# A change to a kernel

A Trainium2 kernel in raw Bass. Each change is traced through the code before it is run; then its result is given, and at the end why.

## The inputs

From the reference program:

~~~python
D_MODEL = 2048
BATCH = 1
SEQ = 256
DEPTH = 1
GRID_W = 64
D_MIX = D_MODEL
NH_A = 4
DH_A = D_MIX // 2 // NH_A
W_A = NH_A * DH_A
NH_B = 8
DH_B = (D_MIX - W_A) // NH_B
W_B = NH_B * DH_B
CHUNK = 64
WIN_ROWS_MAX = 8
WIN_COLS = 16
D_FF = ((8 * D_MODEL // 3 + 255) // 256) * 256
CONV_W = 3
N_MOD = 6
N_GATES = 4 * NH_A
IN_SIZES = (W_A, W_A, W_A, W_A, N_GATES, W_B, W_B, W_B)
IN_COLS = sum(IN_SIZES)
IN_SPLITS = tuple(int(s) for s in np.cumsum(IN_SIZES)[:-1])
EPS = 1e-6
DEPTH_2 = 2
N_MIXERS = 2
N_A = (DEPTH_2 + N_MIXERS - 1) // N_MIXERS
N_B = DEPTH_2 // N_MIXERS
NORM_EPS = 1e-6
SGU_BLOCK = 128
SGU_WIDTH = 2 * D_MODEL
SGU_GROUPS = 16
SGU_GROUP_DIM = SGU_WIDTH // SGU_GROUPS
MLA_HEADS = 16
Q_LORA_RANK = 448
KV_LORA_RANK = 512
QK_NOPE_DIM = 128
QK_ROPE_DIM = 64
V_HEAD_DIM = 128
MLA_WIDTH = MLA_HEADS * V_HEAD_DIM
ROPE_THETA = 10000.0
Q_BLOCK = 128
_drawn_inputs = setup_inputs
def setup_inputs(seed=0):
    out = dict(first_inputs(seed))
    for name, value in second_inputs(seed + 1).items():
        if name != "x":
            out[name + "_2"] = value
    return out
def setup_inputs(seed=0):
    import zlib
    import numpy as np
    out = dict(_drawn_inputs(seed))
    spreads = {}
    factors = {'g_norm1': 8.0,
     'g_head_a': 8.0,
     'rpb': 8.0,
     'g_norm2': 8.0,
     'conv_b': 8.0,
     'ada_b_2': 3.246,
     'post_g_2': 2.752,
     'sgu_norm_g_2': 6.012,
     'sgu_b_s_2': 5.077,
     'mla_q_norm_g_2': 8.0,
     'mla_kv_norm_g_2': 3.817}
    for name, (base, spread) in spreads.items():
        noise = np.random.default_rng([zlib.crc32(name.encode()), seed]).standard_normal(out[name].shape)
        drawn = base * np.exp(spread * noise) if base else spread * noise
        out[name] = __import__('jax').numpy.asarray(drawn.astype(out[name].dtype))
    for name, factor in factors.items():
        out[name] = (out[name] * factor).astype(out[name].dtype)
    return out
~~~

## The kernel

This version passes the check below. Parts that the changes do not touch are left out, as marked.

~~~python
from contextlib import ExitStack
import concourse.bass as bass
import numpy as np
from concourse import mybir
F32 = mybir.dt.float32
F32R = mybir.dt.float32r
ALU = mybir.AluOpType
ACT = mybir.ActivationFunctionType
AX = mybir.AxisListType
P = 128
D = 2048
KC = D // P
T = 256
TT = T // P
WCOLS = 512
PIECE = 2048
SLOTS = 4
HSLOTS = 3
# ... lines 19 to 32 left out
MH, NOPE, ROPE, VD = 16, 128, 64, 128
QR, KVR = 448, 512
HEADW = NOPE + 2 * ROPE + NOPE + VD
# ... lines 36 to 38 left out
GROW = 36
GPAD = KC * GROW + P - GROW
COLUMNS = {"ka": (8, 1), "qa": (8, 1), "oa": (8, 1), "qb": (8, 1), "kb": (8, 1), "w_out": (16, 1),
           "w_up0": (2 * FH, 1), "w_down0": (16, 2), "w_up1": (2 * FH, 1), "w_down1": (16, 2), "sgu_u": (SC, 1),
           "sgu_z": (SC, 1), "sgu_out": (16, 2), "lat": (8, 1), "mla_z": (16, 1), "mla_out": (16, 1)}
TOKENS = {"va": 2, "vb": 2, "sgu_v": 8}
HALVED = ["ka", "qa", "qb", "kb", "oa", "w_up0", "w_up1", "sgu_u", "sgu_z", "sgu_out", "lat", "mla_z", "mla_out"]
W_IN = ["ka", "qa", "va", "qb", "kb", "vb", "oa"]
STAGES = W_IN + ["w_out", "w_up0", "w_down0", "w_up1", "w_down1", "sgu_v", "sgu_u", "sgu_z", "sgu_out", "lat", "mla_z",
                 "heads", "mla_out"]
NPIECES, NUSES, PBASE, UBASE, HBASE, TBASE, _q, _u, _h, _t = {}, {}, {}, {}, {}, {}, 0, 0, 0, 0
for _name in STAGES:
    PBASE[_name], UBASE[_name], HBASE[_name], TBASE[_name] = _q, _u, _h, _t
    if _name in COLUMNS:
        NPIECES[_name], NUSES[_name] = COLUMNS[_name][0] * COLUMNS[_name][1], COLUMNS[_name][0]
# ... lines 54 to 64 left out
UNITS = 4
# ... lines 66 to 83 left out
for _name, _cols in [("c", KC), ("c2", KC), ("bias", 12 * KC), ("g1", KC), ("ghead", 8), ("g2", KC),
                     ("conv", FC * 4), ("gfinal", KC), ("pre", 2 * KC), ("post", 2 * KC), ("gsgu", SC),
                     ("gq", 4), ("gkv", 4), ("bi", 1), ("bf", 1)]:
    PCOL[_name] = _n
    _n += _cols
# ... lines 89 to 95 stand in the diff
           ("qb", 4): ("scores", 1), ("qb", 6): ("mix", 1), ("kb", 0): ("norm", 1),
           ("kb", 1): ("scores", 2), ("kb", 3): ("mix", 2), ("kb", 5): ("norm", 2),
           ("kb", 6): ("scores", 3), ("vb", 0): ("mix", 3), ("vb", 2): ("norm", 3)}
B_WAVES = {("vb", 3): 0, ("vb", 4): 1, ("vb", 5): 2, ("vb", 7): 3, ("oa", 0): 4, ("oa", 1): 5, ("oa", 2): 6, ("oa", 3): 7,
           ("oa", 4): 8, ("oa", 5): 9}
# ... lines 101 to 106 left out
    def link(self, ins):
        ins.then_inc(self.sem, 1)
        self.count += 1
        self.eng.wait_ge(self.sem, self.count)
def build(nc, a):
    with ExitStack() as ctx:
# ... lines 113 to 121 left out
        def sem(name):
            return ctx.enter_context(nc.semaphore(name))
# ... lines 124 to 127 left out
        raw = sb("raw", [P, SLOTS, PIECE])
        w_lo = at_("w_lo", [P, SLOTS, PIECE], o_raw, F32R)
        w_hi = sb("w_hi", [P, HSLOTS, PIECE], F32R)
# ... lines 131 to 137 left out
        ones = sb("ones", [P, P])
        rstd = sb("rstd", [P, T])
        o_ssq = cursor[0]
        ssq = sb("ssq", [P, 2, T])
        sqt = sb("sqt", [P, 2, T])
# ... lines 143 to 176 left out
        hb = sqt
# ... lines 178 to 181 left out
        ssqg = work("ssqg", [P, 2, T], 12288)
        sqtg = work("sqtg", [P, 2, T], 12800)
# ... lines 184 to 190 left out
        pre_bufs = [nt[:, 0:2, :], nt[:, 2:4, :], ssq[:, :, :], sqt[:, :, :]]
# ... lines 192 to 203 left out
        hd = [work(f"hd{j}", [P, 1408], o) for j, o in enumerate((0, 6144, 13568, 14976))]
# ... lines 205 to 207 left out
        pr = [b[:, 1024:1408] for b in hd]
        pt = [work(f"pt{j}", [P, 384], o) for j, o in enumerate((1408, 7552))] + \
             [at_(f"pt{j}", [P, 384], o_nt + 384 * (j - 2)) for j in (2, 3)]
        pm = [ctx.enter_context(nc.psum_tensor(f"pm{b}", [P, 512], F32)) for b in range(2)]
        px = [ctx.enter_context(nc.psum_tensor(f"px{b}", [P, 512], F32)) for b in range(4)]
# ... lines 213 to 218 stand in the diff
        x_in = sem("x_in")
        mix_const_in = sem("mix_const_in")
        wmask_in = sem("wmask_in")
        bias_in = sem("bias_in")
        mla_const_in = sem("mla_const_in")
        hi_ready = sem("hi_ready")
        lo_ready = sem("lo_ready")
        piece_done = sem("piece_done")
# ... lines 227 to 234 left out
        sq_ready = sem("sq_ready")
        sq_added = sem("sq_added")
# ... lines 237 to 239 left out
        ms_ready = sem("ms_ready")
# ... lines 241 to 244 left out
        h_ready = sem("h_ready")
# ... lines 246 to 248 left out
        dve_step = sem("dve_step")
# ... lines 250 to 289 left out
        sqg_ready = sem("sqg_ready")
        sqg_added = sem("sqg_added")
# ... lines 292 to 322 left out
        o_ready = sem("o_ready")
        out_done = sem("out_done")
        slot_full = [sem(f"slot_full{s}") for s in range(SLOTS)]
# ... lines 326 to 328 left out
        bank_free = [sem(f"bank_free{b}") for b in range(3)]
# ... lines 330 to 342 left out
        def halves(ap, n=2):
            return ap.rearrange("p (a b) -> p a b", a=n)
        def whole(ap):
            return ap.bitcast(F32)
        def both(ap):
            return lambda c: (ap[:, c, :], ap[:, c, 0:T])
        def piece(stage, j):
            return PBASE[stage] + j
# ... lines 351 to 365 left out
        def _(sp):
# ... lines 367 to 379 left out
            for q, (stage, j) in enumerate(STAGE_OF):
                if q >= SLOTS:
                    sp.wait_ge(piece_done, q - SLOTS + 1)
                src = a["w_in"][q] if stage in W_IN else a[stage][j]
                sp.dma_start(raw[:, q % SLOTS, 0:elems(q)], src).then_inc(slot_full[q % SLOTS], 16)
# ... lines 385 to 397 left out
        def _(pe):
            def sums(q):
                for u in SUM_AT.get(q, ()):
                    pe.wait_ge(ada_used, u * APIECES + APIECES)
                    pe.wait_ge(unit_taken, u)
                    for c in range(UCOLS // P):
                        mm = pe.matmul(pv[:, c:c + 1], acc[:, u % 2, c * P:(c + 1) * P], ones[:, 0:1], start=True, stop=True)
                    mm.then_inc(unit_summed, 1)
            def columns(stage, c, src, need=None, late=None, order=None):
                n = UBASE[stage] + c
                dst, kc, parts = ring[n % 3], 0, COLUMNS[stage][1]
                if n >= 3:
                    pe.wait_ge(bank_free[n % 3], n // 3)
                for part in range(parts):
                    q = piece(stage, c * parts + part)
                    count = elems(q) // P
                    sums(q)
                    if late is not None:
                        late()
                    pe.wait_ge(lo_ready, q + 1)
                    wh, wl = (halves(w[:, s, 0:count * P], count) for w, s in ((w_hi, q % HSLOTS), (w_lo, q % SLOTS)))
                    for n_, k in enumerate(order or range(count)):
                        if need is not None and kc % 4 == 0:
                            need(kc // 4)
                        hl, hi = src(kc - n_ + k)
                        last = part == parts - 1 and n_ == count - 1
                        pe.matmul(dst[:, :], wh[:, k, :], hl, start=(kc == 0), stop=False, skip_group_check=True)
# ... lines 425 to 437 stand in the diff
                        dst = ring[(n + tt) % 3]
                        if part == 0 and n + tt >= 3:
# ... lines 440 to 445 stand in the diff
                            mm = pe.matmul(dst[:, :], h_lo, wh[:, k, :], start=False, stop=(kc == KC - 1), skip_group_check=True)
                        if part == 3 and tt == 0:
                            mm.then_inc(tokens_0, 1)
                    mm.then_inc(piece_done, 1)
                    if after is not None:
                        after(4 * blk + part)
            def sum_first(u):
                pe.wait_ge(ada_used, u * APIECES + APIECES)
                if u:
                    pe.wait_ge(unit_taken, u)
                for c in range(UCOLS // P):
# ... lines 457 to 481 stand in the diff
            pe.wait_ge(ident_in, 16)
            pe.wait_ge(gw_lo_ready, 1)
            for kc in range(KC):
                pe.wait_ge(h_ready, kc + 1)
                h_hi, h_lo = h[:, kc, 0:T], h[:, kc, T:2 * T]
                for g in range(2):
                    dst, cols = px[0][:, g * T:(g + 1) * T], slice(kc * GROW, kc * GROW + P)
                    pe.matmul(dst, gw_hi[:, g, cols], h_hi, start=(kc + g == 0), stop=False, skip_group_check=True)
                    pe.matmul(dst, gw_hi[:, g, cols], h_lo, start=False, stop=False, skip_group_check=True)
                    mm = pe.matmul(dst, gw_lo[:, g, cols], h_hi, start=False, stop=(kc == KC - 1), skip_group_check=True)
            mm.then_inc(gate_ps, 1)
            def a_head_scores(hd_):
# ... lines 494 to 499 left out
                for sc in range(TT):
                    for dc in range(2):
                        pe.matmul(px[0][:, sc * T:(sc + 1) * T], ka[:, 2 * hd_ + dc, sc * P:(sc + 1) * P],
                                  qa[:, 2 * hd_ + dc, :], start=(dc == 0), stop=(dc == 1))
                for d in range(2):
                    r = hd_ + 32 * d
                    mm = pe.matmul(px[1 + d][:, :], ident[0:GROW, r:r + 1].to_broadcast([GROW, P]), neg_rows[0:GROW, :],
                                   start=True, stop=True)
                mm.then_inc(a_scores, 1)
            def a_head_mix(hd_):
# ... lines 510 to 515 left out
                for d in range(2):
                    for sc in range(TT):
                        pe.matmul(px[3][:, d * T:(d + 1) * T], ones[:, :], decay[:, d, sc * T:(sc + 1) * T],
                                  start=(sc == 0), stop=(sc == 1))
                    for ec in range(2):
                        for sc in range(TT):
                            mm = pe.matmul(px[1 + d][:, ec * T:(ec + 1) * T],
# ... lines 523 to 525 left out
            def a_head_norm(hd_):
                pe.wait_ge(a_sq, hd_ + 1)
                for ec in range(2):
                    mm = pe.matmul(px[3][:, 0:T], ones[:, :], hb[:, ec, :], start=(ec == 0), stop=(ec == 1))
                mm.then_inc(a_ss, 1)
            def b_wave(w):
                if 0 <= w - 1 < NH_B:
                    hd_ = w - 1
                    pe.wait_ge(b_probs, hd_ + 1)
                    for sc in range(TT):
                        for tt in range(TT):
                            mm = pe.transpose(px[hd_ % 4][:, sc * T + tt * P:sc * T + (tt + 1) * P],
                                              s_b[hd_ % 2][:, tt, sc * P:(sc + 1) * P], ident[:, :])
                    mm.then_inc(b_pt, 1)
                if 0 <= w - 2:
# ... lines 541 to 546 left out
                    for sc in range(TT):
                        mm = pe.matmul(px[hd_ % 4][:, 0:T], vb[:, sc, hd_ * DH_B:(hd_ + 1) * DH_B], pt_b[hd_ % 2][:, sc, :],
                                       start=(sc == 0), stop=(sc == 1))
                    mm.then_inc(b_num, 1)
                if w < NH_B:
# ... lines 552 to 557 left out
                    for tt in range(TT):
                        mm = pe.matmul(px[w % 4][:, tt * T:(tt + 1) * T], qb[:, w, tt * P:(tt + 1) * P], kb[:, w, :],
                                       start=True, stop=True)
                    mm.then_inc(b_scores, 1)
            def mixed(kc):
                return both(hx)(kc - 8) if 8 <= kc < 14 else both(h)(kc)
            def w_in_after(part, j):
                if (part, j) == ("ka", 7):
                    pe.wait_ge(rows_ready, 1)
                    for sc in range(TT):
                        mm = pe.transpose(px[1][:, sc * GROW:(sc + 1) * GROW], gates[0:GROW, 5, sc * P:(sc + 1) * P],
                                          ident[0:GROW, 0:GROW])
                    mm.then_inc(bcol_ps, 1)
                if (part, j) in A_STEPS:
                    step, k = A_STEPS[part, j]
                    {"scores": a_head_scores, "mix": a_head_mix, "norm": a_head_norm}[step](k)
                if (part, j) in B_WAVES:
                    b_wave(B_WAVES[part, j])
            for part in W_IN:
# ... lines 577 to 579 left out
                else:
                    for c in range(8):
                        columns(part, c, both(h))
                        w_in_after(part, c)
            for c in range(KC):
                columns("w_out", c, mixed, (lambda g: pe.wait_ge(mix_ready, 2 * (g + 1))) if c == 0 else None,
                        order=[*range(8, KC), *range(8)] if c == 0 else None)
# ... lines 587 to 598 stand in the diff
                s, r = g // 2 % 2, g % 2
                if g == 0:
                    pe.wait_ge(v_normed, 2)
                    pe.wait_ge(mix_zeroed, 1)
                if r == 0:
# ... lines 604 to 606 left out
                for c in range(2):
                    for n in range(TT):
                        mm = pe.matmul(px[g % 4][:, c * T + n * P:c * T + (n + 1) * P],
# ... lines 610 to 612 left out
            for c in range(SC):
                columns("sgu_u", c, both(h))
                if c >= SC - GROUPS:
                    mix_group(c - (SC - GROUPS))
            stage_columns("sgu_z")
            for c in range(KC):
                columns("sgu_out", c, both(y), (lambda g: pe.wait_ge(y_lo_ready, 4 * (g + 1))) if c == 0 else None)
            sum_squares("post0")
            pe.wait_ge(ms_ready, SUMS["post0"])
# ... lines 622 to 628 stand in the diff
            def latent_squares():
                pe.wait_ge(lat_sq, 2)
                for c in range(4):
                    mm = pe.matmul(px[2][:, 0:T], ones[:, :], lsq[:, c, :], start=(c == 0), stop=(c == 3))
                mm.then_inc(ss_ready, 1)
                for c in range(4, 8):
                    rows = slice(0, P) if c < 7 else slice(64, P)
                    mm = pe.matmul(px[2][:, T:2 * T], ones[rows, :], lsq[rows, c, :], start=(c == 4), stop=(c == 7))
                mm.then_inc(ss_ready, 1)
            def rotated_key():
                pe.wait_ge(mla_const_in, 16)
                pe.wait_ge(vm_taken, GROUPS)
                pe.matmul(px[1][:, 0:T], rot, lat[0:ROPE, 7, :], start=True, stop=True).then_inc(kr_rot, 1)
            def doubled_key():
                pe.wait_ge(kr_ready, 1)
                pe.matmul(px[1][:, T:2 * T], twice, kr1, start=True, stop=True).then_inc(kr_twice, 1)
            for c in range(MH):
                columns("mla_z", c, both(h), late={2: latent_squares, 9: rotated_key, 14: doubled_key}.get(c))
# ... lines 647 to 654 left out
            bank_a = [pm[0], pm[1], ps, pv]
            def head_step(i, step):
                for st, hn, j in head_stages(i, step):
                    A, B = bank_a[j], px[j]
                    if st == 0:
                        q = piece("heads", hn)
                        pe.wait_ge(head_free[j], i + 1)
                        pe.wait_ge(lo_ready, q + 1)
                        wh, wl = (halves(w[:, s, 0:4 * HEADW], 4) for w, s in ((w_hi, q % HSLOTS), (w_lo, q % SLOTS)))
                        for kc in range(4):
                            first, last = kc == 0, kc == 3
                            for dst, lo, c in ((A[:, 0:T], 0, 4 + kc), (A[:, T:2 * T], NOPE, 4 + kc),
                                               (B[:, 0:T], NOPE + 2 * ROPE, kc)):
                                cols = slice(lo, lo + P)
                                pe.matmul(dst, wh[:, kc, cols], lat_hl[:, c, 0:T], start=(first and lo != NOPE), stop=False,
                                          skip_group_check=True)
                                pe.matmul(dst, wh[:, kc, cols], lat_hl[:, c, T:2 * T], start=False, stop=False, skip_group_check=True)
                                pe.matmul(dst, wl[:, kc, cols], lat_hl[:, c, 0:T], start=False, stop=last, skip_group_check=True)
                            for tt in range(TT):
                                dst, vc = B[:, T + tt * P:T + (tt + 1) * P], slice(HEADW - VD, HEADW)
                                l_hi, l_lo = lat_hl[:, kc, tt * P:(tt + 1) * P], lat_hl[:, kc, T + tt * P:T + (tt + 1) * P]
                                pe.matmul(dst, l_hi, wh[:, kc, vc], start=False, stop=False, skip_group_check=True)
                                pe.matmul(dst, l_hi, wl[:, kc, vc], start=False, stop=False, skip_group_check=True)
                                mm = pe.matmul(dst, l_lo, wh[:, kc, vc], start=False, stop=last, skip_group_check=True)
                        mm.then_inc(piece_done, 1)
# ... lines 680 to 694 left out
                    else:
                        pe.wait_ge(m_ptsb, hn + 1)
                        pe.matmul(A[:, 0:T], kv[j][:, T:T + P], pt[j][:, 0:T], start=True, stop=False, skip_group_check=True)
                        pe.matmul(A[:, P:T], kv[j][:, T + P:2 * T], pt[j][:, T:T + P], start=False, stop=True,
                                  skip_group_check=True).then_inc(m_num, 1)
            for i in range(MH // BODY + 1):
                for j in range(BODY):
# ... lines 702 to 708 stand in the diff
            chain = Chain(act, act_step)
            def split(q):
                if q >= HSLOTS:
                    act.wait_ge(piece_done, q - HSLOTS + 1)
                n = elems(q)
                act.wait_ge(slot_full[q % SLOTS], (q // SLOTS + 1) * 16)
                act.activation(w_hi[:, q % HSLOTS, 0:n], raw[:, q % SLOTS, 0:n], ACT.Copy).then_inc(hi_ready, 1)
# ... lines 716 to 718 left out
            def begin(stage, j=0):
                q = piece(stage, j)
# ... lines 721 to 723 left out
                    if p + ASLOTS < 12 * UNITS * APIECES:
                        load_ada(p + ASLOTS)
            def first_half(stage, c, dst, src=None):
                act.wait_ge(piece_done, done(stage, c))
                act.activation(dst, bank(stage, c)[:, 0:T], ACT.Copy).then_inc(half_out, 1)
# ... lines 729 to 737 stand in the diff
                act.activation(rstd[:, :], rstd[:, :], ACT.Sqrt).then_inc(std_ready, 1)
            def modulate(norm, shift):
                k = H_NORMS.index(norm)
                for kc in range(KC):
                    act.wait_ge(xn_ready, k * KC + kc + 1)
# ... lines 743 to 748 left out
            for p in range(PAIRS):
                if p >= 4:
                    act.wait_ge(x_sq_taken, p - 3)
                act.activation(pre_bufs[p % 4], x[:, 2 * p:2 * p + 2, :], ACT.Square).then_inc(x_sq, 1)
# ... lines 753 to 764 left out
            def a_head_scores(hd_):
                for d in range(2):
# ... lines 767 to 771 left out
                    act.activation(expm[:, d, :], px[1 + d][:, T:2 * T], ACT.Exp).then_inc(a_exp, 1)
# ... lines 773 to 775 left out
            def gate_out(lo, hi):
                summed("oa", hi - 1)
                act.activation(oa[:, lo:hi, :], oa[:, lo:hi, :], ACT.Sigmoid).then_inc(oa_gated, hi - lo)
            def b_wave(w):
                if 0 <= w - 1 < NH_B:
# ... lines 781 to 784 left out
                    act.activation(flat(pt_b[hd_ % 2][:, :, :]), px[hd_ % 4][:, :], ACT.Copy).then_inc(b_ptsb, 1)
                if 0 <= w - 2:
                    act.wait_ge(b_num, w - 1)
                    act.activation(ob[:, w - 2, :], px[(w - 2) % 4][:, 0:T], ACT.Copy).then_inc(b_out, 1)
# ... lines 789 to 795 left out
            def mix_high(dst, src, c):
                act.activation(dst, src[:, c:c + 2, :], ACT.Copy).then_inc(mix_hi, 1)
            w_in_dst = {"ka": ka, "qa": qa, "va": va, "oa": oa, "qb": qb, "kb": kb, "vb": vb}
            for part, j in W_IN_PIECES:
                dst = w_in_dst[part]
# ... lines 801 to 811 left out
                if part in TOKENS:
                    if j % 4 == 3:
                        blk = j // 4
                        for tt in range(TT):
                            if tt == 0:
                                act.wait_ge(tokens_0, TBASE[part] + blk + 1)
                            else:
                                act.wait_ge(piece_done, piece(part, j + 1))
# ... lines 820 to 851 left out
            def final_squares(p):
                pair_squares("w_down1", "final", p, x_pair(p))
                if p:
                    act.wait_ge(sqg_added, p)
                for j in range(2):
                    sg = act.activation(sqtg[:, j, :], x[:, 2 * p + j, :], ACT.Square, scale=pcol("gfinal", 2 * p + j))
                sg.then_inc(sqg_ready, 1)
            for half in range(2):
                up, down = f"w_up{half}", f"w_down{half}"
# ... lines 861 to 886 left out
            for blk in range(TOKENS["sgu_v"]):
                for j in range(4):
                    begin("sgu_v", 4 * blk + j)
                for tt in range(TT):
                    if tt == 0:
                        act.wait_ge(tokens_0, TBASE["sgu_v"] + blk + 1)
                    else:
                        act.wait_ge(piece_done, piece("sgu_v", 4 * blk + 4))
                    act.activation(v_sgu[:, tt, blk * WCOLS:(blk + 1) * WCOLS], bank("sgu_v", TT * blk + tt)[:, :], ACT.Gelu,
                                   accum_out=stat[:, tt, blk:blk + 1]).then_inc(freed("sgu_v", TT * blk + tt)[0], 1)
            act.wait_ge(h_ready, 3 * KC)
# ... lines 898 to 959 left out
            for p in range(PAIRS):
# ... lines 961 to 963 left out
                act.activation(pre_bufs[p % 4], x[:, 2 * p:2 * p + 2, :], ACT.Square).then_inc(pre_sq, 1)
# ... lines 965 to 974 left out
            for c in range(MH):
# ... lines 976 to 986 left out
                if c == 14:
                    act.wait_ge(kr_twice, 1)
                    act.activation(kro[:, :], px[1][:, T:2 * T], ACT.Copy).then_inc(kro_ready, 1)
# ... lines 990 to 994 left out
            def head_step(i, step):
                for st, hn, j in head_stages(i, step):
                    A, B = [pm[0], pm[1], ps, pv][j], px[j]
                    if st == 0:
                        begin("heads", hn)
                        act.wait_ge(piece_done, piece("heads", hn + 1))
# ... lines 1001 to 1027 left out
        def _(dve):
            chain = Chain(dve, dve_step)
            tt_ = dve.tensor_tensor
            ts_ = dve.tensor_scalar
            stt = dve.scalar_tensor_tensor
            def split(q):
                dve.wait_ge(hi_ready, q + 1)
                n = elems(q)
                tt_(w_lo[:, q % SLOTS, 0:n], raw[:, q % SLOTS, 0:n], whole(w_hi[:, q % HSLOTS, 0:n]),
                    ALU.subtract).then_inc(lo_ready, 1)
            def add_ada(p):
                u, k = divmod(p, APIECES)
                cond, dst = 0 if u < 6 * UNITS else 1, acc[:, u % 2, :]
# ... lines 1041 to 1043 left out
                for r in range(2):
                    w, c = ada[:, p % ASLOTS, r * UCOLS:(r + 1) * UCOLS], csil[:, cond, 2 * k + r:2 * k + r + 1]
                    if k + r == 0:
                        ins = ts_(dst, w, c, None, ALU.mult)
                    else:
                        ins = stt(dst, w, c, dst, ALU.mult, ALU.add)
# ... lines 1050 to 1053 left out
            def take(u):
                dve.wait_ge(unit_summed, u + 1)
                bias = PCOL["bias"] + 4 * u
                tt_(mods[:, 4 * u:4 * u + 4], pv[:, 0:4], par[:, bias:bias + 4], ALU.add).then_inc(unit_taken, 1)
                dve.wait_ge(unit_taken, u + 1)
            def begin(stage, j=0, urgent=None):
                q = piece(stage, j)
                if q + AHEAD < TOTAL:
                    split(q + AHEAD)
                if urgent is not None:
# ... lines 1064 to 1068 left out
            def second_half(stage, c, dst):
                dve.wait_ge(half_out, halved(stage, c))
                tt_(dst, dst, bank(stage, c)[:, T:2 * T], ALU.add).then_inc(freed(stage, c)[0], 1)
            def first_piece(u, parity, k):
                dve.wait_ge(ada_full[k], u * 16 + 16)
                buf = ada[:, k, :] if k < ASLOTS else e1[:, k - ASLOTS, :]
                for r in range(2):
                    w, c = buf[:, r * UCOLS:(r + 1) * UCOLS], csil[:, 0, 2 * k + r:2 * k + r + 1]
                    dst = acc_first[:, parity, r, :]
                    if k == 0:
                        ins = ts_(dst, w, c, None, ALU.mult)
                    else:
                        dve.wait_ge(first_even if r == 0 else ada_used, u * APIECES + k)
                        ins = stt(dst, w, c, dst, ALU.mult, ALU.add)
                    ins.then_inc(first_even if r == 0 else ada_used, 1)
            def clear_squares(*more):
                for buf in more:
# ... lines 1086 to 1094 stand in the diff
                chain.link(dve.reciprocal(dst[:, :], rstd[:, :]))
            def modulation(norm, g, gc, scale):
                chain.link(stt(gain[:, H_NORMS.index(norm), :], mods[:, scale * KC:(scale + 1) * KC], 1.0, pcols(g, KC, gc),
                               ALU.add, ALU.mult))
            def normed(norm, shift):
                k = H_NORMS.index(norm)
                def xn(kc):
                    stt(nt[:, kc % 4, :], x[:, kc, :], gain[:, k, kc:kc + 1], rstd[:, :], ALU.mult, ALU.mult).then_inc(xn_ready, 1)
                for kc in range(3):
                    xn(kc)
                for kc in range(KC):
                    dve.wait_ge(hh_ready, k * KC + kc + 1)
                    stt(h[:, kc, T:2 * T], nt[:, kc % 4, :], mod(shift, kc), whole(h[:, kc, 0:T]), ALU.add, ALU.subtract).then_inc(h_ready, 1)
                    if kc + 3 < KC:
                        if kc:
                            dve.wait_ge(h_ready, k * KC + kc)
                        xn(kc + 3)
            def residual(stage, c, gate):
                dve.wait_ge(piece_done, done(stage, c))
                xc, src = x[:, c, :], bank(stage, c)
                chain.link(stt(xc, src[:, 0:T], mod(gate, c), xc, ALU.mult, ALU.add))
                stt(xc, src[:, T:2 * T], mod(gate, c), xc, ALU.mult, ALU.add).then_inc(freed(stage, c)[0], 1)
            dve.memset(ones[:, :], 1.0).then_inc(ones_set, 1)
            dve.memset(gates[0:GROW, :, :], 0.0)
            dve.wait_ge(silu_c, 1)
            for u in range(FIRST_UNITS):
# ... lines 1121 to 1124 left out
                if u == 1:
                    dve.wait_ge(gw_hi_ready, 1)
                    tt_(gw_lo[:, :, :], gw[:, :, :], whole(gw_hi[:, :, :]), ALU.subtract).then_inc(gw_lo_ready, 1)
                if u == 5:
                    rsqrt_mean("norm1", D)
# ... lines 1130 to 1135 left out
            def gate_step(n):
                if n == 0:
                    dve.wait_ge(gate_ps, 1)
                    chain.link(ts_(gates[G, 0, :], px[0][G, 0:T], pcol("bi", 0, G), None, ALU.add))
                    chain.link(ts_(gates[G, 1, :], px[0][G, T:2 * T], pcol("bf", 0, G), None, ALU.add))
                    stt(gates[G, 2, :], gates[G, 1, :], -1.0, gates[G, 1, :], ALU.mult, ALU.min).then_inc(gate_rows, 1)
                elif n == 1:
                    dve.wait_ge(gate_exp, 1)
                    chain.link(stt(gates[G, 1, :], gates[G, 1, :], 0.0, gates[G, 3, :], ALU.min, ALU.subtract))
                    for rows, step in ((slice(0, NH_A), 1), (slice(32, GROW), -1)):
                        chain.link(dve.tensor_tensor_scan(gates[rows, 4, ::step], ones[rows, 0:1].to_broadcast([NH_A, T]),
                                                          gates[rows, 1, ::step], 0.0, ALU.mult, ALU.add))
                    chain.link(tt_(gates[G, 5, :], gates[G, 0, :], gates[G, 4, :], ALU.subtract))
# ... lines 1149 to 1154 left out
                else:
                    dve.wait_ge(bcol_ps, 1)
                    dve.tensor_copy(flat(bcol[:, :, :]), px[1][:, 0:2 * GROW]).then_inc(bcol_ready, 1)
            def a_head_scores(hd_):
# ... lines 1159 to 1163 left out
                for d in range(2):
                    tt_(halves(decay[:, d, :]), over(px[1 + d][:, 0:T], 2), halves(mask_a[:, d, :]), ALU.add).then_inc(a_arg, 1)
                for d in range(2):
                    dve.wait_ge(a_exp, 2 * hd_ + d + 1)
                    stt(decay[:, d, :], px[0][:, :], SCALE_A, decay[:, d, :], ALU.mult, ALU.mult).then_inc(a_probs, 1)
            def a_head_mix(hd_):
# ... lines 1170 to 1177 left out
                tt_(hb[:, :, :], hf[:, :, :], hf[:, :, :], ALU.mult).then_inc(a_sq, 1)
            def a_head_norm(hd_):
                dve.wait_ge(a_ss, hd_ + 1)
                ts_(expm[:, 0, :], px[3][:, 0:T], 1.0 / DH_A, EPS, ALU.mult, ALU.add).then_inc(a_ms, 1)
# ... lines 1182 to 1194 left out
            def b_arguments(hd_):
# ... lines 1196 to 1199 left out
                for tt in range(TT):
                    lo = hd_ * 6 * GRID_W + (2 - 2 * tt) * GRID_W
                    ins = stt(s_b[j][:, tt, :], px[hd_ % 4][:, tt * T:(tt + 1) * T], SCALE_B, bias_rows[:, lo:lo + T],
# ... lines 1203 to 1206 left out
            def gated(p):
                dve.wait_ge(oa_gated, 2 * p + 2)
                pair = oa[:, 2 * p:2 * p + 2, :]
                tt_(pair, pair, an[:, 2 * p:2 * p + 2, :], ALU.mult).then_inc(a_gated, 1)
            def mix_low(dst, src, c, n):
                dve.wait_ge(mix_hi, n)
                tt_(dst[:, :, T:2 * T], src[:, c:c + 2, :], whole(dst[:, :, 0:T]), ALU.subtract).then_inc(mix_ready, 1)
            w_in_dst = {"ka": ka, "qa": qa, "oa": oa, "qb": qb, "kb": kb}
            gate_step(0)
            for part, j in W_IN_PIECES:
# ... lines 1217 to 1222 left out
                if (part, j) == ("qa", 4):
                    dve.wait_ge(bias_in, 16)
                    dve.wait_ge(wmask_in, 16)
                    chain.link(tt_(bias_b[:, :, :], bias_b[:, :, :], over(wmask[:, :], NH_B * 6), ALU.add))
# ... lines 1227 to 1235 left out
                if (part, j) in A_STEPS:
                    step, k = A_STEPS[part, j]
                    {"scores": a_head_scores, "mix": a_head_mix, "norm": a_head_norm}[step](k)
# ... lines 1239 to 1242 left out
            for p in range(4):
                mix_low(h[:, 2 * p:2 * p + 2, :], oa, 2 * p, 5 + p)
            clear_squares()
            for c in range(KC):
                begin("w_out", c)
# ... lines 1248 to 1254 stand in the diff
            for j in range(2):
                dve.memset(gpad[:, j, 0:1], 0.0)
                chain.link(dve.memset(gpad[:, j, T + 1:T + 2], 0.0))
            def glu_low(k):
                dve.wait_ge(glu_hi_ready, k + 1)
                tt_(glu[:, k % FH, T:2 * T], conv[:, k % 2, :], whole(glu[:, k % FH, 0:T]), ALU.subtract).then_inc(glu_lo_ready, 1)
            def final_squares(p):
                dve.wait_ge(sqg_ready, p + 1)
                tt_(ssqg[:, :, :], ssqg[:, :, :], sqtg[:, :, :], ALU.add).then_inc(sqg_added, 1)
                add_squares("final", p)
            for half in range(2):
                up, down = f"w_up{half}", f"w_down{half}"
                for i in range(FH):
                    k = half * FH + i
                    begin(up, 2 * i)
                    if i:
                        glu_low(k - 1)
                    second_half(up, 2 * i, gpad[:, k % 2, 1:1 + T])
                    begin(up, 2 * i + 1)
# ... lines 1274 to 1277 left out
                    second_half(up, 2 * i + 1, uu[:, k % 2, :])
                    dve.wait_ge(*freed(up, 2 * i + 1))
                    dve.wait_ge(gelu_ready, k + 1)
                    tt_(conv[:, k % 2, :], conv[:, k % 2, :], uu[:, k % 2, :], ALU.mult).then_inc(glu_ready, 1)
                if half == 1:
                    clear_squares(ssqg)
                for j in range(NPIECES[down]):
                    begin(down, j)
                    if j == 0:
                        glu_low(half * FH + FH - 1)
                    if half == 1 and j and j % 4 == 0:
# ... lines 1289 to 1302 stand in the diff
            chain.link(tt_(rstd[:, :], rstd[:, :], rs1[:, :], ALU.mult))
            normed("pre0", S0)
            dve.wait_ge(h_ready, 3 * KC)
            for s in range(2):
                ins = dve.memset(mixw[64:P, s, :, 0:64], 0.0)
# ... lines 1308 to 1319 left out
            def mixed_group(g):
                dve.wait_ge(vm_ready, g + 1)
                bs = mixw[:, g // 2 % 2, g % 2, P:2 * P]
                for c in range(2):
                    ins = stt(halves(stmp[:, g % 2, c * T:(c + 1) * T]), halves(px[g % 4][:, c * T:(c + 1) * T]),
# ... lines 1325 to 1328 left out
                tt_(gg, gg, halves(stmp[:, g % 2, :]), ALU.mult).then_inc(vm_taken, 1)
# ... lines 1330 to 1343 left out
            def y_product(c):
                dve.wait_ge(z_silu, c + 1)
                tt_(ztmp[:, c % 4, :], ztmp[:, c % 4, :], gu[:, c, :], ALU.mult).then_inc(y_ready, 1)
            def y_low(c):
                dve.wait_ge(y_hi_ready, c + 1)
                tt_(y[:, c, T:2 * T], ztmp[:, c % 4, :], whole(y[:, c, 0:T]), ALU.subtract).then_inc(y_lo_ready, 1)
# ... lines 1350 to 1357 left out
            for j in range(NPIECES["sgu_out"]):
                begin("sgu_out", j)
                if j == 0:
                    y_product(SC - 1)
                    y_low(SC - 2)
                    y_low(SC - 1)
                if j % 4 == 0 and j:
# ... lines 1365 to 1371 stand in the diff
                for free, n in last_freed(stage):
                    dve.wait_ge(free, n)
                for p in range(PAIRS):
                    for kc in (2 * p, 2 * p + 1):
                        ins = stt(y_[:, kc, :], y_[:, kc, :], gain[:, 4, kc:kc + 1], rstd[:, :], ALU.mult, ALU.mult)
                    if p % 2:
                        ins.then_inc(y_scaled, 1)
                    else:
                        chain.link(ins)
                        xp = x[:, 2 * p:2 * p + 2, :]
                        tt_(xp, xp, y_[:, 2 * p:2 * p + 2, :], ALU.add).then_inc(x_ready, 1)
            post("sgu_out", "post0", 0, G0, y0)
            modulation("pre1", "pre", KC, C1)
            rsqrt_mean("pre1", D)
# ... lines 1386 to 1389 left out
            for c in range(MH):
                begin("mla_z", c)
                second_half("mla_z", c, zo[:, c, :])
                if c == 3:
                    rsqrt_mean("kv", KVR, 0, src=px[2])
                    for k in range(4):
                        ins = stt(lat[:, k, :], lat[:, k, :], pcol("gkv", k), rstd[:, :], ALU.mult, ALU.mult)
                    ins.then_inc(lat_normed, 1)
                    dve.wait_ge(lat_normed, 1)
                if c == 5:
                    rsqrt_mean("q", QR, 1, src=px[2])
                    for k in range(4):
                        rows = slice(0, P) if k < 3 else slice(64, P)
                        ins = stt(lat[rows, 4 + k, :], lat[rows, 4 + k, :], pcol("gq", k, rows), rstd[rows, :], ALU.mult, ALU.mult)
                    ins.then_inc(lat_normed, 1)
                    dve.wait_ge(lat_normed, 2)
                if c == 7:
                    for part in range(2):
                        k = slice(4 * part, 4 * part + 4)
                        dve.wait_ge(lat_hi_ready, part + 1)
                        tt_(lat_hl[:, k, T:2 * T], lat[:, k, :], whole(lat_hl[:, k, 0:T]), ALU.subtract).then_inc(lat_lo_ready, 1)
                if c == 11:
                    dve.wait_ge(kr_rot, 1)
                    tt_(krt, px[1][0:ROPE, 0:T], sin, ALU.mult)
                    chain.link(tt_(kr1, lat[0:ROPE, 7, :], cos, ALU.mult))
                    tt_(kr1, kr1, krt, ALU.add).then_inc(kr_ready, 1)
            def head_step(i, step):
                for st, hn, j in head_stages(i, step):
                    A, B = [pm[0], pm[1], ps, pv][j], px[j]
                    if st == 0:
                        begin("heads", hn)
                        dve.wait_ge(m_qn, hn + 1)
                        tt_(qr[j], A[:, T:2 * T], turn, ALU.mult).then_inc(m_rope, 1)
# ... lines 1423 to 1434 left out
                    elif st == 3:
                        dve.wait_ge(m_num, hn + 1)
                        zc = zo[:, hn, :]
                        tt_(zc, zc, A[:, 0:T], ALU.mult).then_inc(head_free[j], 1)
                for st, hn, j in head_stages(i, step):
                    if st == 3:
                        dve.wait_ge(m_hi, hn + 1)
                        tt_(h[:, hn, T:2 * T], zo[:, hn, :], whole(h[:, hn, 0:T]), ALU.subtract).then_inc(o_ready, 1)
            for i in range(MH // BODY + 1):
                for j in range(BODY):
                    head_step(i, j)
            clear_squares()
            for c in range(KC):
                begin("mla_out", c)
# ... lines 1449 to 1455 stand in the diff
    t = np.arange(T)
    mask_a = np.zeros((P, 2, TT, T), f)
    for sc in range(TT):
        s = (np.arange(P) + sc * P)[:, None]
        mask_a[:, 0, sc] = np.where(t[None] >= s, 0.0, NEG)
# ... lines 1461 to 1465 left out
    half = ROPE // 2
# ... lines 1467 to 1474 left out
    for m in range(half):
        cst[m + half, 896 + m] = -1.0
        cst[m, 896 + m + half] = 1.0
# ... lines 1478 to 1490 left out
def lay_out(i):
# ... lines 1492 to 1533 left out
    up = i["w_up"][0]
    u, g = up[:, :D_FF].reshape(D, FC, 1, P), up[:, D_FF:].reshape(D, FC, 1, P)
    up = np.concatenate([g, u], axis=2)
    for half in range(2):
# ... lines 1538 to 1543 left out
    for half in range(2):
# ... lines 1545 to 1580 left out
~~~

## The check

Each version is built for the chip and then run in the instruction-level simulator with its race detector on. The run must end, and the outputs must be finite and agree with the reference within bounds. A version can fail by a data race, a semaphore race, a deadlock, NaN or inf, wrong values, a read of memory that it has not written, or a refusal by the build. The simulator fills memory that was never written with NaN and refuses most reads of bytes that still belong to an earlier tile.

## Change 1, to the kernel above

~~~diff
--- before.py
+++ after.py
@@ -89,7 +89,8 @@
 NPAR = _n
 PAIRS = KC // 2
 NORMS = ["norm2", "final", "post0", "post1"]
-ADDED = {n: PAIRS * (i + 1) for i, n in enumerate(NORMS)}
+ADDED = {n: (PAIRS - 1) * (i + 1) for i, n in enumerate(NORMS)}
+SQUARED = {n: PAIRS * (i + 1) for i, n in enumerate(NORMS)}
 SUMS = {n: i + 1 for i, n in enumerate(["norm1", "norm2", "final", "finalg", "post0", "pre1", "kv", "q", "post1"])}
 H_NORMS = ["norm1", "norm2", "pre0", "pre1"]
 A_STEPS = {("va", 7): ("scores", 0), ("qb", 1): ("mix", 0), ("qb", 3): ("norm", 0),
@@ -213,6 +214,7 @@
         pv = ctx.enter_context(nc.psum_tensor("pv", [P, 512], F32))
         ps = ctx.enter_context(nc.psum_tensor("ps", [P, 512], F32))
         ring = [pm[0], pm[1], ps]
+        pn = px[0]
         const_in = sem("const_in")
         ident_in = sem("ident_in")
         mask_in = sem("mask_in")
@@ -425,13 +427,27 @@
                         mm = pe.matmul(dst[:, 0:T], wl[:, k, :], hi, start=False, stop=last, skip_group_check=True)
                         kc += 1
                     mm.then_inc(piece_done, 1)
+            def column_pair(stage, src, need):
+                n, q = UBASE[stage], piece(stage, 0)
+                for c in range(2):
+                    pe.wait_ge(bank_free[(n + c) % 3], (n + c) // 3)
+                    sums(q + c)
+                pe.wait_ge(lo_ready, q + 2)
+                for kc in range(KC):
+                    need(kc)
+                    hl, hi = src(kc)
+                    for c in range(2):
+                        dst = ring[(n + c) % 3]
+                        wh, wl = (halves(w[:, s, :], KC) for w, s in ((w_hi, (q + c) % HSLOTS), (w_lo, (q + c) % SLOTS)))
+                        pe.matmul(dst[:, :], wh[:, kc, :], hl, start=(kc == 0), stop=False, skip_group_check=True)
+                        mm = pe.matmul(dst[:, 0:T], wl[:, kc, :], hi, start=False, stop=(kc == KC - 1), skip_group_check=True)
+                        if kc == KC - 1:
+                            mm.then_inc(piece_done, 1)
             def tokens(stage, blk, need=None, after=None):
                 n = UBASE[stage] + TT * blk
                 for part in range(4):
                     q = piece(stage, 4 * blk + part)
                     sums(q)
-                    if need is not None:
-                        need(part)
                     pe.wait_ge(lo_ready, q + 1)
                     wh, wl = (halves(w[:, s, :], 4) for w, s in ((w_hi, q % HSLOTS), (w_lo, q % SLOTS)))
                     for tt in range(TT):
@@ -440,6 +456,8 @@
                             pe.wait_ge(bank_free[(n + tt) % 3], (n + tt) // 3)
                         for k in range(4):
                             kc = 4 * part + k
+                            if need is not None and tt == 0:
+                                need(kc)
                             h_hi, h_lo = h[:, kc, tt * P:(tt + 1) * P], h[:, kc, T + tt * P:T + (tt + 1) * P]
                             pe.matmul(dst[:, :], h_hi, wh[:, k, :], start=(kc == 0), stop=False, skip_group_check=True)
                             pe.matmul(dst[:, :], h_hi, wl[:, k, :], start=False, stop=False, skip_group_check=True)
@@ -457,25 +475,37 @@
                     for r in range(2):
                         mm = pe.matmul(pv[:, c:c + 1], acc_first[:, u % 2, r, c * P:(c + 1) * P], ones[:, 0:1], start=(r == 0), stop=(r == 1))
                 mm.then_inc(unit_summed, 1)
-            def sum_squares(name, src=ssq, half=0):
-                pe.wait_ge(sq_added if src is ssq else sqg_added, ADDED[name] if src is ssq else PAIRS)
+            def sum_squares(name, half=0):
+                total, last = (ssqg, sqtg) if half else (ssq, sqt)
+                if half:
+                    pe.wait_ge(sqg_added, PAIRS - 1)
+                else:
+                    pe.wait_ge(sq_added, ADDED[name])
                 if SUMS[name] - half > 1:
                     pe.wait_ge(ms_ready, SUMS[name] - half - 1)
                 for j in range(2):
-                    mm = pe.matmul(ps[:, half * T:(half + 1) * T], ones[:, :], src[:, j, :], start=(j == 0), stop=(j == 1))
+                    pe.matmul(pn[:, half * T:(half + 1) * T], ones[:, :], total[:, j, :], start=(j == 0), stop=False)
+                if half:
+                    pe.wait_ge(sqg_ready, PAIRS)
+                else:
+                    pe.wait_ge(sq_ready, SQUARED[name])
+                for j in range(2):
+                    mm = pe.matmul(pn[:, half * T:(half + 1) * T], ones[:, :], last[:, j, :], start=False, stop=(j == 1))
                 mm.then_inc(ss_ready, 1)
             def h_needed(norm):
-                return lambda g: pe.wait_ge(h_ready, H_NORMS.index(norm) * KC + 4 * (g + 1))
+                return lambda kc: pe.wait_ge(h_ready, H_NORMS.index(norm) * KC + kc + 1)
             def stage_columns(stage, need=None):
-                for c in range(COLUMNS[stage][0]):
-                    columns(stage, c, both(h), need if c == 0 else None)
+                if need is not None:
+                    column_pair(stage, both(h), need)
+                for c in range(2 if need is not None else 0, COLUMNS[stage][0]):
+                    columns(stage, c, both(h))
             pe.wait_ge(ones_set, 1)
             for u in range(3):
                 sum_first(u)
             for p in range(PAIRS):
                 pe.wait_ge(x_sq, p + 1)
                 for j in range(2):
-                    mm = pe.matmul(ps[:, 0:T], ones[:, :], pre_bufs[p % 4][:, j, :], start=(p + j == 0), stop=(p + j == PAIRS))
+                    mm = pe.matmul(pn[:, 0:T], ones[:, :], pre_bufs[p % 4][:, j, :], start=(p + j == 0), stop=(p + j == PAIRS))
                 mm.then_inc(x_sq_taken if p < PAIRS - 1 else ss_ready, 1)
             for u in range(3, FIRST_UNITS):
                 sum_first(u)
@@ -587,12 +617,12 @@
             sum_squares("norm2")
             for half in range(2):
                 up, down = f"w_up{half}", f"w_down{half}"
-                stage_columns(up, h_needed("norm2"))
+                stage_columns(up, h_needed("norm2") if half == 0 else None)
                 for c in range(COLUMNS[down][0]):
                     need = (lambda g: pe.wait_ge(glu_lo_ready, half * FH + min(4 * g + 4, FH))) if c == 0 else None
                     columns(down, c, both(glu), need)
             sum_squares("final")
-            sum_squares("final" + "g", ssqg, 1)
+            sum_squares("finalg", 1)
             for blk in range(TOKENS["sgu_v"]):
                 tokens("sgu_v", blk, h_needed("pre0") if blk == 0 else None)
             def mix_group(g):
@@ -622,7 +652,7 @@
             for c in range(KC):
                 if c % 2 == 0:
                     pe.wait_ge(pre_sq, c // 2 + 1)
-                mm = pe.matmul(ps[:, 0:T], ones[:, :], pre_bufs[c // 2 % 4][:, c % 2, :], start=(c == 0), stop=(c == KC - 1))
+                mm = pe.matmul(pn[:, 0:T], ones[:, :], pre_bufs[c // 2 % 4][:, c % 2, :], start=(c == 0), stop=(c == KC - 1))
                 if c % 2:
                     mm.then_inc(pre_summed if c < KC - 1 else ss_ready, 1)
             stage_columns("lat", h_needed("pre1"))
@@ -702,7 +732,8 @@
                     head_step(i, j)
             for j in range(4):
                 pe.wait_ge(head_free[j], MH // BODY + 1)
-            stage_columns("mla_out", lambda g: pe.wait_ge(o_ready, 4 * (g + 1)))
+            for c in range(KC):
+                columns("mla_out", c, both(h), (lambda g: pe.wait_ge(o_ready, 4 * (g + 1))) if c == 0 else None)
             sum_squares("post1")
         @block.scalar
         def _(act):
@@ -729,9 +760,8 @@
             def summed(stage, c):
                 act.wait_ge(*freed(stage, c))
             def squares(name, p, src):
-                n = p + ADDED[name] - PAIRS
-                if n:
-                    act.wait_ge(sq_added, n)
+                if p:
+                    act.wait_ge(sq_added, p + ADDED[name] - (PAIRS - 1))
                 act.activation(flat(sqt[:, :, :]), src, ACT.Square).then_inc(sq_ready, 1)
             def root(name):
                 act.wait_ge(ms_ready, SUMS[name])
@@ -1086,9 +1116,9 @@
                     dve.memset(flat(buf[:, :, :]), 0.0)
                 chain.link(dve.memset(flat(ssq[:, :, :]), 0.0))
             def add_squares(name, p):
-                dve.wait_ge(sq_ready, p + 1 + ADDED[name] - PAIRS)
+                dve.wait_ge(sq_ready, p + 1 + SQUARED[name] - PAIRS)
                 tt_(ssq[:, :, :], ssq[:, :, :], sqt[:, :, :], ALU.add).then_inc(sq_added, 1)
-            def rsqrt_mean(name, width, half=0, dst=rstd, src=ps):
+            def rsqrt_mean(name, width, half=0, dst=rstd, src=pn):
                 dve.wait_ge(ss_ready, SUMS[{"final": "finalg", "kv": "q"}.get(name, name)])
                 ts_(rstd[:, :], src[:, half * T:(half + 1) * T], 1.0 / width, EPS, ALU.mult, ALU.add).then_inc(ms_ready, 1)
                 dve.wait_ge(std_ready, SUMS[name])
@@ -1248,7 +1278,6 @@
                 if c and c % 2 == 0:
                     add_squares("norm2", c // 2 - 1)
                 residual("w_out", c, GA1)
-            add_squares("norm2", PAIRS - 1)
             rsqrt_mean("norm2", D)
             modulation("norm2", "g2", 0, SC2)
             normed("norm2", SH2)
@@ -1289,14 +1318,12 @@
                         final_squares(j // 4 - 1)
                     if j % 2:
                         residual(down, j // 2, GA2)
-                if half == 1:
-                    final_squares(PAIRS - 1)
             k = H_NORMS.index("pre0")
             modulation("pre0", "pre", 0, C0)
             chain.link(tt_(gain[:, k, :], gain[:, k, :], pcols("gfinal", KC), ALU.mult))
             rsqrt_mean("final", D, dst=rs1)
             chain.link(tt_(rstd[:, :], rs1[:, :], rs1[:, :], ALU.mult))
-            chain.link(tt_(rstd[:, :], rstd[:, :], ps[:, T:2 * T], ALU.mult))
+            chain.link(tt_(rstd[:, :], rstd[:, :], pn[:, T:2 * T], ALU.mult))
             ts_(rstd[:, :], rstd[:, :], 1.0 / D, EPS, ALU.mult, ALU.add).then_inc(ms_ready, 1)
             dve.wait_ge(std_ready, SUMS["finalg"])
             chain.link(dve.reciprocal(rstd[:, :], rstd[:, :]))
@@ -1365,7 +1392,6 @@
                     add_squares("post0", j // 4 - 1)
                 if j % 2:
                     second_half("sgu_out", j // 2, y0[:, j // 2, :])
-            add_squares("post0", PAIRS - 1)
             def post(stage, name, layer, gate, y_):
                 chain.link(tt_(gain[:, 4, :], pcols("post", KC, layer * KC), mods[:, gate * KC:(gate + 1) * KC], ALU.mult))
                 rsqrt_mean(name, D)
@@ -1449,7 +1475,6 @@
                 if c and c % 2 == 0:
                     add_squares("post1", c // 2 - 1)
                 second_half("mla_out", c, y1[:, c, :])
-            add_squares("post1", PAIRS - 1)
             post("mla_out", "post1", 1, G1, y1)
 def constants():
     f = np.float32
~~~

### Trace

1. Inventory, in diff order.
 - `ADDED` becomes 7 per norm; new `SQUARED` is 8 per norm.
 - `pn = px[0]` is named.
 - `column_pair` is new: two ring banks, weight slots of pieces q and q+1, `bank_free`, `lo_ready`, `piece_done`.
 - `tokens` waits per kc instead of per part.
 - `sum_squares` reads `ssq`/`ssqg` and then `sqt`/`sqtg`, writing `pn`.
 - `h_needed` counts one kc; `stage_columns` uses the pair when a need is given.
 - The norm1 sums move to `pn`.
 - `w_up1` loses its need; the `finalg` call is respelled.
 - The pre1 sums move to `pn`.
 - `mla_out` gets explicit `columns` calls.
 - `squares` on ScalarE waits only for p > 0.
 - `add_squares` waits by `SQUARED`; `rsqrt_mean` defaults to `pn`.
 - Four last adds on VectorE disappear (one is `final_squares(PAIRS - 1)`), and the finalg read moves to `pn`.

2. Counts. `PAIRS` is 8, so `ADDED` is 7, 14, 21, 28 and `SQUARED` is 8, 16, 24, 32. The VectorE loops call the add with `c // 2 - 1` for c = 2..14, thus p = 0..6; `w_down1` and `sgu_out` use `j // 4 - 1` for j = 4..28, also 0..6. That is seven `sq_added` per norm. ScalarE posts eight `sq_ready`. For "final", p = 0 the add waits `sq_ready` 0+1+16-8 = 9, the first square after norm2's eight. For p = 6 it waits 15. ScalarE p = 1 waits `sq_added` 1+14-7 = 8, and p = 7 waits 14. All counts match.

3. Does the PE read `sqt` at the right moment? It waits `sq_added` 7 (norm2), reads `ssq`, waits `sq_ready` 8, then reads `sqt`. The eighth square is issued after `sq_added` 7, so `sqt` then holds pair 7 and `ssq` holds pairs 0 to 6. The result is ssq + sqt over j = 0, 1 in one group, with `start=(j == 0)` only on the first matmul and `stop=(j == 1)` on the last. The sum is complete. For finalg, `sqg_added` reaches 7 and `sqg_ready` reaches 8, both reachable.

4. Does consecutive adding into `ssq` remain ordered on VectorE? Add p waits for square p, which ScalarE issues after `sq_added` of add p-1 completed. The first add follows the linked memset. Closed.

5. `squares` with p = 0 no longer waits. Can ScalarE overwrite `sqt` while the PE reads the previous norm's last pair? The PE posts `ss_ready` on the final matmul, VectorE waits it in `rsqrt_mean`, posts `ms_ready`, and `root` does `act.wait_ge(ms_ready, SUMS[name])`. Every later ScalarE square follows a `root`. For post1, p = 0, the previous reader is the pre1 sum through `pre_bufs[3]`, closed by the pre1 root. For pre1 itself, `pre_bufs[2]` and `[3]` are `ssq` and `sqt`; the even pairs of x reach their final value through `x_ready`, which VectorE posts after post0's `ss_ready`, and the odd pairs follow `y_scaled`, which it posts after that too. Memsets of `ssq` on VectorE come after its own `ss_ready` wait. Closed.

6. Removing the last add removes VectorE's wait on the eighth square. In `post`, `y_[:, kc, :]` is scaled in place, and the eighth square reads y. `rsqrt_mean` waits `ss_ready`, which the PE posts after `sq_ready` reached its `SQUARED` value. So y is not overwritten early. In norm2 and final, VectorE's next use of x comes only after that point. `sqtg` is now read last by the PE; VectorE waits finalg's `ss_ready` before moving on, and ScalarE waits a `ms_ready` after it. The SP loads into the work region are left out, so their gating cannot be stated.

7. `pn` is px[0]. Who else touches that bank?
 - norm1: VectorE reads it before making h; the gate matmuls into px[0] wait `h_ready`. Ordered.
 - norm2: the last earlier users are heads 0 and 4 of the B mixer. ScalarE copies px[0] into `ob`, and `w_out` waits `mix_ready`, which lies behind that copy. Ordered.
 - final: `pn[:, 0:T]` closes before finalg starts in `[T:2T]`. The Trainium skill's PSUM page says `first_mm` clears bits over the whole bank but not data, so the finished half survives. VectorE waits `SUMS["finalg"]` = 4 before reading either half, so no read meets a write in the bank.
 - Mix groups use px[0] after the `sgu_v` tokens waited `h_ready` of pre0, which follows both reads.
 - post0: `y_lo_ready` follows the mixed groups' px[0] reads. pre1 follows `ms_ready` 5.
 - Heads: B = px[0] for j = 0; the PE waited `h_ready` of pre1 already. post1 comes after `head_free` and `o_ready`; part of the head code is left out, but the printed chain runs through `m_ptsb`, `m_num` and `head_free`.
 The `ms_ready` waits for norm2, final, finalg, post0, post1 are 1, 2, 2, 4, 8, each reachable.

8. `column_pair` for `w_up0`. `UBASE` is 5·8 + 2·4 + 16 = 64. c = 0 uses ring[1] and waits 64//3 = 21; units 1, 4, ..., 61 are 21. c = 1 uses ring[2] and waits 21; units 2, ..., 62 are 21. The residuals post these before normed. No self-wait. The two groups lie in different banks, so neither `start` clears the other.
 Pieces: w_hi slots q%3 and (q+1)%3 differ; split(q+1) needs `piece_done` q-1, already reached. The SP load of q+1 needs q-2. So `lo_ready` q+2 needs nothing from the pair itself. If `AHEAD` is 1, split(q+1) comes in `begin` of piece q, which follows `normed`; `normed` waits only on ScalarE and itself, so it still arrives. The order within the queue gives `piece_done` for q, then q+1, and the skill's TensorE page says matmuls complete in program order.
 Shapes: `elems` is 2048 for a one-part column, `halves(..., 16)` gives [P, 16, 128]; hl is 512 wide into a 512 bank. Legal.

9. `sums(q + 1)` now runs before piece q is computed. If a unit were due exactly there and its `ada_used` count came from VectorE's `begin` of piece q+1, VectorE would be held in `second_half` of piece q and a cycle would form. `SUM_AT` and the body of `begin` that places the adds are left out. The same holds for "lat". This question stays open; units come roughly once in eight pieces, so a hit is not implied.

10. Finer waits. `h_ready` rises once per kc in order, after both the high and low halves of that kc; waiting k·16+kc+1 covers hl and hi. In `tokens`, need runs at tt = 0 and tt = 1 rereads the same kc. `columns` still calls `need(kc // 4)`, and its remaining users (`mla_out`, `w_down`, `sgu_out`, `w_out`) pass group lambdas. `w_up1` reads an h already waited for in `w_up0`. Closed.

11. Weighing. Counts, group flags, buffer reuse and bank order all close on printed lines. The riskiest new access is the PE read of `sqt` against the next norm's unwaited first square, closed by `act.wait_ge(ms_ready, SUMS[name])`. What remains is the unprinted placement of the unit sums in step 9. The forecast is a pass, with a hang as the alternative.

Verdict before the run: it passes the check (chance of passing: 80 in 100).

### Result

The version passed the check.

## Why change 1 passed

A near version failed with a data race:

~~~text
PsumBankConflict: PSUM bank conflict (core 0): PE WRITE(ps) and the earlier DVE READ(ps) both use PSUM bank 7, partitions 0-31, and nothing orders them: the earlier instruction is DVE instruction #669 and engine PE is only synchronized with DVE instructions through #667.
[cut]
~~~

From that version to this one (the hunks that bear on the fault; 5 others are left out):

~~~diff
--- before.py
+++ after.py
@@ -215,4 +215,5 @@
         ps = ctx.enter_context(nc.psum_tensor("ps", [P, 512], F32))
         ring = [pm[0], pm[1], ps]
+        pn = px[0]
         const_in = sem("const_in")
         ident_in = sem("ident_in")
@@ -484,5 +485,5 @@
                     pe.wait_ge(ms_ready, SUMS[name] - half - 1)
                 for j in range(2):
-                    pe.matmul(ps[:, half * T:(half + 1) * T], ones[:, :], total[:, j, :], start=(j == 0), stop=False)
+                    pe.matmul(pn[:, half * T:(half + 1) * T], ones[:, :], total[:, j, :], start=(j == 0), stop=False)
                 if half:
                     pe.wait_ge(sqg_ready, PAIRS)
~~~

The weak spot is the early start of `sum_squares`. It now begins after `pe.wait_ge(sq_added, ADDED[name])`, seven adds, instead of eight. In the `w_out` loop the seventh add (c = 14) stands before `residual("w_out", c, GA1)` for c = 14 and 15. Seven adds therefore no longer show that VectorE has finished reading the ring banks.

By the trace's base, `w_out` starts at unit 48, so column 14 is unit 62, and 62 mod 3 = 2 selects `ps`. The near version wrote its sums to `ps`. Its message has the PE writing `ps` while VectorE read #669 is unordered, with synchronisation only through #667. That likely is the add followed by the residual of column 14; the message does not name the pair.

In the starting kernel `ps` was safe because `add_squares("norm2", PAIRS - 1)` followed the last residual, and the PE waited for that eighth add.

Here `pn = px[0]`, with the matmul into `pn`, takes the sums out of `ring = [pm[0], pm[1], ps]`. Residual reads and sum writes then use different banks. The earlier px[0] users are ordered for norm2 by the `mix_ready` waits of `w_out`. The rule that a bank shared by two engines needs an order comes from the message and the Trainium skill's PSUM page. A run on a chip is not run.

The trace in hindsight. Step 7 decided it, by walking the users of px[0]. Step 11 overstates when it says that everything closes "on printed lines" and that only step 9 remains: step 6 leaves the gating of the SP loads open, and step 7 names head code that is left out. The trace still missed the central point: it never asked what the seven-add wait stopped proving about the ring banks, so it did not see why the sums had to leave `ps`. Step 11 ranked the `sqt` read as riskiest, while the near run points at the bank.

The pass shows that step 9's open doubt, `sums(q + 1)` ahead of piece q, causes no deadlock in the simulated run. Step 9 rested on left-out `SUM_AT` and `begin`, and its "once in eight pieces" was a guess. Step 5's "Every later ScalarE square follows a `root`", step 7's head code and step 8's `AHEAD` also lean on left-out lines.

To carry over. When a PE wait is lowered so that a sum starts earlier, list what the old count also proved, here the last residual reads of ring banks, and check whether the sum's PSUM bank is one of those banks.
